# A change to a kernel

A Trainium2 kernel in raw Bass. Each change is traced through the code before it is run; then its result is given, and at the end why.

## The inputs

From the reference program:

~~~python
D_MODEL = 1024
BATCH = 1
SEQ = 512
DEPTH = 2
N_A_LAYERS = DEPTH // 2
N_B_LAYERS = DEPTH - N_A_LAYERS
PLE_DIM = 256
D_FF = 4 * D_MODEL
NORM_EPS = 1e-6
RWKV_HEAD = 64
RWKV_HEADS = D_MODEL // RWKV_HEAD
DECAY_LORA = max(32, int(round(D_MODEL ** 0.5 * 1.8 / 32)) * 32)
AAA_LORA = max(32, int(round(D_MODEL ** 0.5 * 1.8 / 32)) * 32)
GATE_LORA = max(32, int(round(0.6 * D_MODEL ** 0.8 / 32)) * 32)
GN_EPS = 64e-5
DIFF_HEAD = 64
DIFF_HEADS = D_MODEL // (2 * DIFF_HEAD)
DIFF_QK = DIFF_HEADS * 2 * DIFF_HEAD
DIFF_V = DIFF_HEADS * 2 * DIFF_HEAD
Q_BLOCK = 128
N_BUCKETS = 32
MAX_DIST = 128
kernel_name = "yoco_rwkv7_diffattn_hybrid"
_drawn_inputs = setup_inputs
def setup_inputs(seed: int = 0) -> dict:
    key = jax.random.key(seed)
    ks = iter(jax.random.split(key, 40))
    nrm = lambda shape, s: jax.random.normal(next(ks), shape, jnp.float32) * s
    uni = lambda shape, lo, hi: jax.random.uniform(next(ks), shape, jnp.float32, lo, hi)
    D, NA, NB = D_MODEL, N_A_LAYERS, N_B_LAYERS
    return {
        "x": nrm((BATCH, SEQ, D), 1.0),
        "p": nrm((DEPTH, BATCH, SEQ, PLE_DIM), 1.0),
        "norm_g": 1.0 + nrm((DEPTH, 3, D), 0.05),
        "mlp_w1": nrm((DEPTH, D, D_FF), D ** -0.5),
        "mlp_w2": nrm((DEPTH, D_FF, D), D_FF ** -0.5),
        "ple_w_up": nrm((DEPTH, PLE_DIM, D), PLE_DIM ** -0.5),
        "ple_w_gate": nrm((DEPTH, D, D), D ** -0.5),
        "rwkv_mix": uni((NA, 6, D), 0.0, 1.0),
        "rwkv_w_rkvo": nrm((NA, 4, D, D), D ** -0.5),
        "rwkv_w0": uni((NA, D), -4.0, 1.0),
        "rwkv_w1": nrm((NA, D, DECAY_LORA), D ** -0.5),
        "rwkv_w2": nrm((NA, DECAY_LORA, D), 0.5 * DECAY_LORA ** -0.5),
        "rwkv_a0": nrm((NA, D), 0.1),
        "rwkv_a1": nrm((NA, D, AAA_LORA), D ** -0.5),
        "rwkv_a2": nrm((NA, AAA_LORA, D), AAA_LORA ** -0.5),
        "rwkv_g1": nrm((NA, D, GATE_LORA), D ** -0.5),
        "rwkv_g2": nrm((NA, GATE_LORA, D), GATE_LORA ** -0.5),
        "rwkv_k_k": 0.85 + nrm((NA, D), 0.05),
        "rwkv_k_a": 1.0 + nrm((NA, D), 0.05),
        "rwkv_r_k": nrm((NA, RWKV_HEADS, RWKV_HEAD), 0.1),
        "rwkv_ln_w": 1.0 + nrm((NA, D), 0.05),
        "rwkv_ln_b": nrm((NA, D), 0.02),
        "kv_norm_g": 1.0 + nrm((D,), 0.05),
        "w_k_shared": nrm((D, DIFF_QK), D ** -0.5),
        "w_v_shared": nrm((D, DIFF_V), D ** -0.5),
        "k_norm_g": 1.0 + nrm((DIFF_HEAD,), 0.05),
        "diff_w_q": nrm((NB, D, DIFF_QK), D ** -0.5),
        "diff_q_norm_g": 1.0 + nrm((NB, DIFF_HEAD), 0.05),
        "diff_lam": nrm((NB, 4, DIFF_HEAD), 0.1),
        "diff_subln_g": 1.0 + nrm((NB, 2 * DIFF_HEAD), 0.05),
        "diff_w_o": nrm((NB, DIFF_V, D), DIFF_V ** -0.5),
        "rel_bias": nrm((N_BUCKETS, DIFF_HEADS), 0.5),
    }
def setup_inputs(seed=0):
    import zlib
    import numpy as np
    out = dict(_drawn_inputs(seed))
    spreads = {}
    factors = {'rwkv_w1': 2.931,
     'rwkv_w2': 2.918,
     'rwkv_a0': 2.71,
     'rwkv_k_k': 4.864,
     'rwkv_ln_b': 4.792,
     'kv_norm_g': 2.918,
     'k_norm_g': 5.953,
     'diff_q_norm_g': 5.622,
     'diff_lam': 7.351,
     'diff_subln_g': 3.316}
    for name, (base, spread) in spreads.items():
        noise = np.random.default_rng([zlib.crc32(name.encode()), seed]).standard_normal(out[name].shape)
        drawn = base * np.exp(spread * noise) if base else spread * noise
        out[name] = __import__('jax').numpy.asarray(drawn.astype(out[name].dtype))
    for name, factor in factors.items():
        out[name] = (out[name] * factor).astype(out[name].dtype)
    return out
~~~

## The kernel

This version passes the check below. Parts that the changes do not touch are left out, as marked.

~~~python
import math
from contextlib import ExitStack
import numpy as np
import concourse.bass as bass
from concourse import mybir
F32 = mybir.dt.float32
F32R = mybir.dt.float32r
ALU = mybir.AluOpType
ACT = mybir.ActivationFunctionType
AX = mybir.AxisListType
P = 128
D = 1024
S = 512
CT = D // P
TT = S // P
FF = 4 * D
PLE = 256
HD = 64
# ... lines 19 to 30 left out
NV = 20
MIX_R, MIX_W, MIX_K, MIX_V, MIX_A, MIX_G = range(6)
# ... lines 33 to 41 left out
C_END = C_SEG + S
# ... lines 43 to 87 left out
    def __call__(self, ins):
        self.mark(ins)
        self.wait()
N_W1, N_A1, N_G1, N_WA2, N_K, N_R, N_V, N_G2, N_WO = 0, 1, 2, 3, 4, 8, 12, 16, 17
L_MLP = (21, 74)
N_KS, N_VS, N_Q, N_DO = 58, 62, 66, 70
# ... lines 94 to 99 stand in the diff
          rwkv_w2, rwkv_a0, rwkv_a1, rwkv_a2, rwkv_g1, rwkv_g2, rwkv_k_k, rwkv_k_a, rwkv_r_k, rwkv_ln_w,
          rwkv_ln_b, kv_norm_g, w_k_shared, w_v_shared, k_norm_g, diff_w_q, diff_q_norm_g, diff_lam,
          diff_subln_g, diff_w_o, rel_bias, consts, out):
    bias_rows = nc.dram_tensor("bias_rows", [8, 640], F32, kind="Internal").ap()
    ctx = ExitStack()
    with ctx:
# ... lines 106 to 108 left out
        def at(name, offset, shape, dtype=F32):
            size = int(np.prod(shape[1:])) * 4
            assert offset + size <= slab_bytes, (name, offset, size)
            return nc.alloc_sbuf_tensor_at(name, shape, dtype, offset=base + offset)
        W_RAW, W_HI, W_LO, XH, XL, XX = 0, 16384, 32768, 49152, 65536, 81920
        ST, HIDH, HIDL, RSTD, TMP, CST = 98816, 180736, 186880, 193024, 195072, 203264
        wraw = at("wraw", W_RAW, [P, 2, 2048])
        whi = at("whi", W_HI, [P, 2, 2048], F32R)
        wlo = at("wlo", W_LO, [P, 2, 2048], F32R)
        xh = at("xh", XH, [P, CT, S], F32R)
        xl = at("xl", XL, [P, CT, S], F32R)
        X = at("X", XX, [P, CT, S + 4])
        lora_h = at("lora_h", HIDH, [P, 3, S], F32R)
# ... lines 122 to 127 stand in the diff
        PV = at("PV", CST + 4 * C_END, [P, CT, NV])
        small = at("small", CST + 4 * C_END + 4 * CT * NV, [P, 224])
        x_ss, x_rms = small[:, 4:8], small[:, 112:116]
        hv = small[:, 0:4]
        omka = small[:, 12:20]
        gC = small[:, 20:84]
        eps_n, eps_g, eps_0 = small[:, 84:85], small[:, 85:86], small[:, 86:87]
        lamf = small[:, 87:88]
        st_n, st_l, st_r = (small[:, 134 + 8 * k:142 + 8 * k] for k in range(3))
        lamw = small[:, 108:112]
        subg = small[:, 160:161]
        qk_gain = small[:, 161:162]
        one_col = small[:, 184:217]
        St = at("St", ST, [P, 5, CT, S])
        LW, R_, K_, A_, V_ = range(5)
        xtok = at("xtok", ST + 2 * 16384, [P, TT, D])
        vrows = at("vrows", ST + 3 * 16384, [NV, D])
        hrows = at("hrows", ST + 3 * 16384 + 4096, [3, P])
        xtok2 = at("xtok2", XX, [P, TT, D])
        gn_c = at("gn_c", ST + 3 * 16384, [P, C_HOT - C_CEN])
        head_sel, head_exp = gn_c[:, P:P + 48], gn_c[:, P + 48:]
        centre = at("centre", CST + 4 * C_END + 4 * CT * NV + 896, [P, P])
# ... lines 150 to 175 left out
        KT = at("KT", ST, [P, CT, S])
        QT = at("QT", ST + 16384, [P, CT, S])
        VT = at("VT", ST + 32768, [P, CT, TT, P])
        strip = at("strip", ST + 49152, [P, 8, S])
# ... lines 180 to 183 left out
        hot = at("hot", ST + 32768, [P, 640])
        relb = at("relb", ST + 32768 + 2560, [P, 8])
        bvec = at("bvec", ST + 32768 + 2624, [8, 640])
        lrow = at("lrow", HIDH + 4096, [P, 4, HD])
        q_last = [at("q14", HIDH + 4096, [P, S]), at("q15", HIDL + 4096, [P, S])]
        OT = at("OT", ST, [P, TT, D])
        O_BANK = (4, 5, 6, 7, 2, 3, 4, 5)
        pb = [ctx.enter_context(nc.psum_tensor(f"pb{i}", [P, S], F32)) for i in range(8)]
        ident = cst[:, C_ID:C_ID + P]
        even, odd = cst[:, C_EVEN:C_EVEN + 1], cst[:, C_ODD:C_ODD + 1]
        ex2 = cst[:, C_EX2:C_EX2 + P]
        bones = cst[:, C_BONES:C_BONES + P]
        ones = cst[:, C_ONES:C_ONES + P]
        tri = cst[:, None, C_TRS:C_TRS + 2 * CH].to_broadcast([P, QUAD, 2 * CH])
        dg_a = cst[:, None, C_DGA:C_DGA + BL].to_broadcast([P, NB, BL])
        dg_b = cst[:, None, C_DGB:C_DGB + BL].to_broadcast([P, NB, BL])
# ... lines 200 to 206 stand in the diff
            z_mm0 z_mm1 z_ev0 z_ev1 u_mm0 u_mm1 u_ev0 u_ev1 grown0 grown1 h_ev0 h_ev1
            y_mm0 y_mm1 y_ev0 y_ev1
            cen_in gn_sq gn_ps gn_rt gn_rs rows_0 rb_ps pr_rdy bon_ps bon_v y_fin x2_tr x2_cp
            hid_f hid_hi hid_rdy sq_rdy p_tr p_hi p_rdy sig upd far_row bv_mm bv_ev
            qk_sq qk_ps qk_rt qk_rs qk_n q_ps v_tr v_ev s_mm lg pexp rec scaled at_rdy at_tr at_ev o_mm o_cp o_sq o_ps o_rt o_rs ob_ps o_f
            fin_tr fin_ev""".split()
        sem = {n: ctx.enter_context(nc.semaphore(n)) for n in names}
        s = type("Sems", (), sem)
        s.x_in = [sem[f"x_in{t}"] for t in range(TT)]
# ... lines 216 to 218 left out
        def vec(c, v):
            return PV[:, c, v:v + 1]
# ... lines 221 to 224 left out
        ROWS = (slice(0, HD), slice(HD, P))
        SWAP = (slice(HD, P), slice(0, HD))
# ... lines 227 to 249 left out
        def _(sp):
            for t in range(TT):
                sp.dma_start(xtok[:, t, :], x[0, t * P:(t + 1) * P, :]).then_inc(s.x_in[t], 16)
            raw = (s.raw0, s.raw1)
            def slot_free(n):
                sp.wait_ge(s.w_lo, n - 1)
            def load(n, par, parts):
                for dst, src in parts:
                    sp.dma_start(dst, src).then_inc(raw[par], 16)
            r0 = wraw[:, 0, :]
            r1 = wraw[:, 1, :]
            def cols(r, w, k=CT):
                return r[:, 0:k * w].rearrange("p (k n) -> p k n", n=w)
            w1v = rwkv_w1[0].rearrange("(k p) n -> p k n", p=P)
# ... lines 264 to 275 stand in the diff
                        sp.wait_ge(s.w_lo, n0 + 2 * i + h - 1)
                        v = block_rows(w, 2 * i + h)
                        for q in range(2):
                            sp.dma_start(cols(wraw[:, (n0 + h) % 2, :], 256)[:, 4 * q:4 * q + 4, :],
                                         v[:, 4 * q:4 * q + 4, :]).then_inc(raw[(n0 + h) % 2], 16)
            def mlp(layer, n0):
                for half in range(2):
                    m0 = n0 + 16 * half
                    with sp.Fori(0, 4) as i:
                        for h in range(2):
                            sp.wait_ge(s.w_lo, m0 + 2 * i + h - 1)
                            v = block_rows(mlp_w1[layer], 8 * half + 2 * i + h)
                            for q in range(2):
                                sp.dma_start(cols(wraw[:, (m0 + h) % 2, :], 256)[:, 4 * q:4 * q + 4, :],
                                             v[:, 4 * q:4 * q + 4, :]).then_inc(raw[(m0 + h) % 2], 16)
                    m0 += 8
                    with sp.Fori(0, 4) as i:
                        for h in range(2):
                            sp.wait_ge(s.w_lo, m0 + 2 * i + h - 1)
                            rows = mlp_w2[layer][half * 2048 + h * 1024:half * 2048 + (h + 1) * 1024, :]
                            v = block_rows(rows, i)
                            for q in range(2):
                                sp.dma_start(cols(wraw[:, (m0 + h) % 2, :], 256)[:, 4 * q:4 * q + 4, :],
                                             v[:, 4 * q:4 * q + 4, :]).then_inc(raw[(m0 + h) % 2], 16)
                    if half == 0:
                        sp.wait_ge(s.hid_rdy, 32 * layer + 16)
                        sp.dma_start(ptok[:, :, :], p[layer, 0].rearrange("(t p) d -> p t d", p=P)).then_inc(s.p_in, 16)
            def up(layer, n):
                slot_free(n)
                v = ple_w_up[layer].rearrange("(k p) n -> p k n", p=P)
                dst = cols(wraw[:, n % 2, :], 1024, 2)
# ... lines 307 to 310 left out
            sp.wait_ge(s.bt_mm, HALF // 2)
            sp.dma_start(gn_c[:, :], consts[:, C_CEN:C_HOT]).then_inc(s.gnc_in, 16)
            for k in range(2):
                sp.wait_ge(s.y_mm[k], HALF)
            for t in range(TT):
                sp.dma_start(xtok2[:, t, :], x[0, t * P:(t + 1) * P, :]).then_inc(s.x2_in, 16)
            sp.wait_ge(s.inv_d, 4)
            sp.wait_ge(s.t5_mm, HALF)
            sp.wait_ge(s.tdg, HALF)
# ... lines 320 to 326 left out
            sp.wait_ge(s.bv_ev, 2)
            sp.dma_start(bias_rows, bvec[:, :]).then_inc(s.bvec_out, 16)
            sp.wait_ge(s.bvec_out, 16)
            for h in range(8):
                src = bass.AP(bias_rows.tensor, 640 * h, [[1, P], [1, S]])
                sp.dma_start(strip[:, h, :], src).then_inc(s.strip_in, 16)
# ... lines 333 to 338 left out
            for c in range(CT // 2):
                sp.wait_ge(s.fin_ev, 2 * (c + 1))
                sp.dma_start(out[0].rearrange("(t p) d -> p t d", p=P)[:, :, 256 * c:256 * (c + 1)],
                             OT[:, :, 256 * c:256 * (c + 1)]).then_inc(s.out_st, 16)
            sp.wait_ge(s.out_st, 16 * (CT // 2))
        @block.gpsimd
        def _(pool):
            for i, src in ((0, k_norm_g.rearrange("(o n) -> o n", o=1)), (1, diff_q_norm_g)):
# ... lines 347 to 352 stand in the diff
            pool.dma_start(centre[:, :], consts[:, C_CEN:C_CEN + P]).then_inc(s.cen_in, 16)
            def low(n, par, rng, first):
                pool.wait_ge(s.w_hi, n + 1)
                if not first:
                    pool.wait_ge(s.pe_step, 8 * (n - 1))
                if rng.stop == 2048:
                    front = slice(0, 1024)
                    pool.tensor_tensor(wlo[:, par, front], wraw[:, par, front], whi[:, par, front].bitcast(F32),
                                       ALU.subtract)
                    rng = slice(1024, 2048)
# ... lines 363 to 382 stand in the diff
            def even_blocks(q):
                pool.wait_ge(s.inv_d, 2 * (q // HALF) + 2)
                if q >= 2:
                    pool.wait_ge(s.u_mm[1], q - 1)
                pool.tensor_scalar(TiT[q % 2][:, :, 0:BL], inv_dt[q // HALF][:, QUAD * (q % HALF):QUAD * (q % HALF + 1), :],
# ... lines 388 to 402 left out
            low(N_G2, 0, slice(0, 2048), False)
# ... lines 404 to 425 left out
            lows(N_DO + 1, N_DO + 3)
            low(N_DO + 3, 1, slice(0, 2048), False)
            lows(L_MLP[1], L_MLP[1] + 32)
            low(L_MLP[1] + 32, 0, slice(0, 2048), False)
            lows(L_MLP[1] + 33, N_ALL)
        @block.tensor
        def _(pe):
            mm = pe.matmul
            def three(o, n, w, xs, first, last):
                (wh, wl), (ah, al) = w, xs
                mm(o, wh, ah, start=first, stop=False)
                mm(o, wh, al, start=False, stop=False)
                return mm(o, wl, ah, start=False, stop=last)
            def wslice(par, c0):
                return whi[:, par, c0:c0 + P], wlo[:, par, c0:c0 + P]
# ... lines 441 to 460 stand in the diff
                pe.wait_ge(s.acc, added(8 * norms[0]))
                mm(pb[bank][:, :], ones, tmp[:, 3, :], start=True, stop=True).then_inc(s.norm_ps, 1)
            def shared_total_six():
                norms[0] += 1
                pe.wait_ge(s.acc, PE_SUMS)
                mm(pb[4][:, :], ones, tmp[:, 3, :], start=True, stop=False)
            def shared_total_two():
                for m in range(2):
                    pe.wait_ge(s.sq_rdy, PE_SUMS + m + 1)
                    ins = mm(pb[4][:, :], ones, tmp[:, m, :], start=False, stop=m == 1)
                ins.then_inc(s.norm_ps, 1)
            def dense_block(n, par, pair, width=2, x_base=None, hook=None, rows=None):
                pe.wait_ge(s.w_lo, n + 1)
                for k in range(CT):
                    if x_base is not None:
                        pe.wait_ge(s.x_ready, x_base + k + 1)
                    if hook and k in hook:
                        hook[k]()
                    for m in range(width):
# ... lines 480 to 493 stand in the diff
                if g == 0:
                    pe.wait_ge(s.dense_a, 2)
                elif g == 1:
                    pe.wait_ge(s.dense_a, 4)
                else:
                    pe.wait_ge(s.dense_a, 4 + 2 * (g - 1))
                pair = 1 - g % 2
# ... lines 501 to 507 stand in the diff
                def f():
                    pe.wait_ge(s.kk_sq, c + 1)
                    j = c % 4
                    mm(pb[4 + c // 4][32 * j:32 * j + 32, :], bones[:, 0:P:4], tmp[:, c % 2, :], start=True, stop=True)\
                        .then_inc(s.kk_ps, 1)
                return f
            def kk_spread(c):
                def f():
# ... lines 516 to 518 left out
                    r = slice(32 * (c % 4), 32 * (c % 4) + 32)
                    mm(pb[(6, 7, 4)[c % 3]][:, :], ex2[r, :], rstd[r, :], start=True, stop=True).then_inc(s.kb_ps, 1)
                return f
            def b_score(q):
                def f():
                    c0, t = units_of(q)
                    if q == 0:
                        pe.wait_ge(s.prep, QUAD)
                        pe.wait_ge(s.dense_v, QUAD)
                        pe.wait_ge(s.kn, 7)
                    if q == HALF:
                        pe.wait_ge(s.prep, CT)
                        pe.wait_ge(s.dense_v, CT)
# ... lines 532 to 535 left out
                    if q == HALF + 2:
                        pe.wait_ge(s.dense_a, 36)
# ... lines 538 to 559 left out
            for t in range(12):
                if t < 2:
                    pe.wait_ge(s.dense_a, 18 + 2 * t)
                elif t < 6:
                    pe.wait_ge(s.dense_a, 20 + 2 * (t - 1))
                elif t < 10:
                    pe.wait_ge(s.dense_v, 2 * (t - 5))
                else:
                    pe.wait_ge(s.dense_a, 28 + 2 * (t - 9))
# ... lines 569 to 571 left out
            pe.wait_ge(s.dense_v, 8)
            def unit(h):
                return ident[ROWS[h], ROWS[h]]
            def kv_turn(b):
# ... lines 576 to 578 left out
                else:
                    pe.wait_ge(s.nl_raw, HALF)
                    pe.wait_ge(s.dense_a, 36)
# ... lines 582 to 892 left out
            def mlp(layer, n0, x_base, ev0):
                for half in range(2):
# ... lines 895 to 912 left out
                    with pe.Fori(0, 2) as i:
                        for g in range(2):
                            pe.wait_ge(s.dense_v, e + 2 * (2 * i + g) - 2)
                            for kb in range(2):
                                n = m0 + 4 * i + 2 * g + kb
                                par = (m0 + kb) % 2
# ... lines 919 to 969 left out
            def q_spread(i):
# ... lines 971 to 974 left out
                mm(pb[7 - i % 2][:, :], ex2[r, :], rstd[r, :], start=True, stop=True).then_inc(s.q_ps, 1)
# ... lines 976 to 980 left out
            def v_turn(i0):
                def f():
                    for i in (i0, i0 + 1):
                        pe.wait_ge(s.dense_v, 80 + i + 1)
# ... lines 985 to 990 left out
            for b in range(4):
                pe.wait_ge(s.dense_v, 72 + 2 * (b - 1))
                dense_block(N_KS + b, b % 2, b % 2, 2, X_KV if b == 0 else None,
                            {5: qk_total(2 * b - 2)} if b else {6: shared_total_six, 7: shared_total_two})
            for b in range(4):
                pe.wait_ge(s.dense_v, 80 + 2 * (b - 1))
                dense_block(N_VS + b, b % 2, b % 2, 2, None, {5: v_turn(2 * b - 2)} if b else {5: qk_total(6)})
            for b in range(4):
                pe.wait_ge(s.dense_v, 88 + 2 * (b - 1))
# ... lines 1000 to 1040 left out
            for i in range(32 + 5):
                if i < 2:
                    pe.wait_ge(s.dense_v, 94 + 2 * i)
# ... lines 1044 to 1072 left out
            for c in range(CT):
# ... lines 1074 to 1076 left out
                for t in range(TT):
                    ins = pe.transpose(pb[4 + c % 4][:, t * P:(t + 1) * P], X[:, c, t * P:(t + 1) * P], ident)
                ins.then_inc(s.fin_tr, 1)
        @block.scalar
        def _(act):
            A = act.activation
            raw = (s.raw0, s.raw1)
            act.dma_start(cst[:, 0:C_QUAR], consts[:, 0:C_QUAR]).then_inc(s.cst_in, 16)
            def row(a):
                return a.rearrange("(o n) -> o n", o=1)
            for dst, src in ((vrows[0:6, :], norm_g.rearrange("a b n -> (a b) n")), (vrows[6:7, :], row(kv_norm_g)),
                             (vrows[7:13, :], rwkv_mix[0]), (vrows[13:14, :], rwkv_w0), (vrows[14:15, :], rwkv_a0),
# ... lines 1089 to 1099 stand in the diff
                if gain is None:
                    A(xh[:, k, :], src, ACT.Copy).then_inc(s.x_hi, 1)
                else:
                    A(xh[:, k, :], src, ACT.Copy, scale=gain).then_inc(s.x_hi, 1)
# ... lines 1104 to 1145 stand in the diff
                A(dst[z], rstd[z, :], ACT.Copy, scale=0.0).then_inc(s.lora_hi, 1)
            act.wait_ge(s.pe_step, 24)
            for m in range(2):
                A(St[:, K_, m, :], pb[m][:, :], ACT.Sigmoid).then_inc(s.dense_a, 1)
            act.wait_ge(s.dense_a, 3)
            A(lora_h[:, 1, :], St[:, K_, 0, :], ACT.Copy).then_inc(s.lora_hi, 1)
# ... lines 1152 to 1158 stand in the diff
                    c = (2 * g + m) % 8
                    kind, bias = (LW, V_W0) if g < 4 else (A_, V_A0)
# ... lines 1161 to 1167 stand in the diff
            def kk_square(c):
                if c >= 2:
                    act.wait_ge(s.kk_ps, c - 1)
                act.wait_ge(s.dense_a, 20 + c + 1)
                A(tmp[:, c % 2, :], St[:, K_, c, :], ACT.Square, scale=vec(c, V_KK)).then_inc(s.kk_sq, 1)
            def kk_root(i):
# ... lines 1174 to 1176 left out
                A(rstd[:, :], pb[4 + i][:, :], ACT.Sqrt, bias=eps_0).then_inc(s.kk_rt, 1)
            def decays(c):
# ... lines 1179 to 1182 left out
                A((prep_a, prep_b)[c % 2][:, :], St[:, R_, c, :], ACT.Exp, scale=KAPPA).then_inc(s.exps, 1)
                A(gC[:, c * 8:(c + 1) * 8], St[:, R_, c, CH - 1:S:CH], ACT.Exp, scale=-KAPPA).then_inc(s.exps, 1)
                act.wait_ge(s.exps, 3 * c + 2)
                A(St[:, R_, c, :], St[:, R_, c, :], ACT.Exp, scale=-KAPPA).then_inc(s.exps, 1)
            def raw_scores(q):
                act.wait_ge(s.bs_mm, q + 1)
                A(NL[q // HALF][:, QUAD * (q % HALF):QUAD * (q % HALF + 1), :].rearrange("p u t -> p (u t)"),
                  pb[score_bank(q)][:, :], ACT.Copy).then_inc(s.nl_raw, 1)
            for t in range(12):
                n = N_K + t
                if t == 9:
                    act.wait_ge(s.prep, QUAD)
                    act.wait_ge(s.dense_v, QUAD)
                    act.wait_ge(s.x_ready, X_V + CT)
# ... lines 1197 to 1204 left out
                if t < 4 or t >= 8:
                    kind, c = (K_, 2 * t) if t < 4 else (V_, 2 * (t - 8))
                    act.wait_ge(s.pe_step, 8 * (n + 1))
                    for m in range(2):
                        A(St[:, kind, c + m, :], pb[2 * (1 - t % 2) + m][:, :], ACT.Copy).then_inc(s.dense_a, 1)
# ... lines 1210 to 1214 left out
                if t < 4:
                    if t == 0:
                        act.wait_ge(s.lam_s, 1)
                        A(lamw[:, 2:4], lamw[:, 0:2], ACT.Exp).then_inc(s.lam_e, 1)
# ... lines 1219 to 1252 left out
            def b_taken(q):
                if q < HALF:
# ... lines 1255 to 1258 left out
                    A(b_rows(q, 1), b_turned(q, 1), ACT.Copy).then_inc(s.bt_ev, 1)
            def lower_taken(q):
                if q < HALF:
# ... lines 1262 to 1264 left out
                    A(Xc[:, :, 0:BL], pb[FI][:, 0:P].rearrange("p (u t) -> p u t", t=BL), ACT.Copy, scale=odd).then_inc(s.xb_ev, 1)
# ... lines 1266 to 1272 left out
            def take_z(x, k):
# ... lines 1274 to 1279 left out
                A(flat(Zs[x]), pb[ZU[x]][:, 0:P], ACT.Copy).then_inc(s.z_ev[x], 1)
            def take_u(x, k):
# ... lines 1282 to 1284 left out
                A(flat(Us[x]), pb[ZU[x]][:, P:2 * P], ACT.Copy).then_inc(s.u_ev[x], 1)
# ... lines 1286 to 1395 left out
            def ple(layer, n, ni):
# ... lines 1397 to 1406 left out
                for b in range(4):
                    if layer == 0 and b == 3:
                        splits(V_KV, 8 * (n + 4), 0, 6)
                    for m in range(2):
                        c = 2 * b + m
                        act.wait_ge(s.dense_v, 64 + 88 * layer + c + 1)
# ... lines 1413 to 1425 left out
            def head_square(i):
                src = KT[:, i, :] if i < 8 else q_raw(i)
                act.wait_ge(s.dense_v, 72 + i + 1 if i < 8 else 88 + i - 8 + 1)
# ... lines 1429 to 1432 left out
                A(tmp[:, i % 2, :], src, ACT.Square).then_inc(s.qk_sq, 1)
            def head_root(i):
                act.wait_ge(s.qk_ps, i + 1)
                A(tmp[:, i % 2, :], pb[4 + i % 2][:, :], ACT.Sqrt, bias=eps_n, scale=1.0 / HD).then_inc(s.qk_rt, 1)
            def v_copy(i):
                act.wait_ge(s.v_tr, i + 1)
                A(VT[:, i, :, :].rearrange("p t v -> p (t v)"), pb[6 + i % 2][:, :], ACT.Copy).then_inc(s.v_ev, 1)
# ... lines 1440 to 1478 left out
            def attn_copy(i):
# ... lines 1480 to 1483 left out
                A(ATt[:, i % 2, 0:w], pb[4][:, 0:w], ACT.Copy).then_inc(s.at_ev, 1)
            def head_take(h):
# ... lines 1486 to 1488 left out
                A(QT[:, h, :], pb[5 + h % 2][:, :], ACT.Copy).then_inc(s.o_cp, 1)
# ... lines 1490 to 1494 left out
            A(rstd[:, :], pb[6][:, :], ACT.Sqrt, bias=eps_n, scale=1.0 / HD).then_inc(s.qk_rt, 1)
# ... lines 1496 to 1506 left out
            A(rstd[:, :], pb[7][:, :], ACT.Sqrt, bias=eps_n, scale=1.0 / P).then_inc(s.o_rt, 1)
            act.wait_ge(s.pe_step, 8 * N_DO)
            for h in range(8):
                act.wait_ge(s.o_f, h + 1)
                split_high(h, tmp[:, 2 + h % 2, :], None, None)
# ... lines 1512 to 1514 left out
            for c in range(CT):
                act.wait_ge(s.fin_tr, c + 1)
                A(OT[:, :, c * P:(c + 1) * P], pb[4 + c % 4][:, :].rearrange("p (t d) -> p t d", d=P), ACT.Copy)\
                    .then_inc(s.fin_ev, 1)
        @block.vector
        def _(dve):
            link = Link(dve, s.vec_link)
            tt, stt, ts = dve.tensor_tensor, dve.scalar_tensor_tensor, dve.tensor_scalar
            dve.memset(eps_n, NORM_EPS).then_inc(s.vec_link, 1)
            dve.memset(eps_g, GN_EPS).then_inc(s.vec_link, 1)
            link.n = 2
            dve.wait_ge(s.vec_link, 2)
            dve.memset(eps_0, 0.0).then_inc(s.small_set, 1)
# ... lines 1528 to 1545 stand in the diff
            link(ts(subg, hv[:, 2:3], 1.0 - LAMBDA_INIT, None, ALU.mult))
            def norm_finish(i):
                dve.wait_ge(s.norm_rt, i)
                link(dve.reciprocal(rstd[:, :], rstd[:, :]))
            def low(k, src, n):
                dve.wait_ge(s.x_hi, n + 1)
                tt(xl[:, k, :], src, xh[:, k, :].bitcast(F32), ALU.subtract).then_inc(s.x_ready, 1)
            def mixes(i, mix):
                ahead = 2 if i != 4 else 1
                def mixed(k):
                    if k >= 2 * ahead or i > 2:
                        dve.wait_ge(s.x_ready, 8 * i + max(k - 2 * ahead, -1) + 1)
                    stt(tmp[:, mix_place(i, k), :], St[:, V_, k, :], vec(k, V_MIX + mix), X[:, k, 4:4 + S], ALU.mult, ALU.add)\
                        .then_inc(s.mix_b, 1)
                for k in range(ahead):
                    mixed(k)
                for k in range(CT):
                    if k + ahead < CT:
                        mixed(k + ahead)
                    dve.wait_ge(s.mix_b, 8 * (i - 2) + k + 1)
                    low(k, tmp[:, mix_place(i, k), :], 8 * i + k)
            def lora_low(dst, high, src, r):
                z = slice(64, 128) if r == slice(0, 64) else slice(0, r.start)
# ... lines 1569 to 1583 stand in the diff
            dve.wait_ge(s.lora_hi, 5)
# ... lines 1585 to 1590 stand in the diff
                    dve.wait_ge(s.cst2_in, 16)
                    dve.wait_ge(s.lora_rdy, 7)
                    dve.wait_ge(s.pe_step, 8 * N_K)
                dve.wait_ge(s.dense_a, 4 + c + 1)
                dve.tensor_tensor_scan(St[:, R_, c, :], cst[:, C_SEG:C_SEG + S], St[:, LW, c, :], 0.0, ALU.mult, ALU.add)\
                    .then_inc(s.g_cum, 1)
# ... lines 1597 to 1599 left out
                tt((prep_a, prep_b)[c % 2][:, :], St[:, R_, c, :], St[:, LW, c, :], ALU.subtract).then_inc(s.g_cum, 1)
            def kk_invert(i):
                dve.wait_ge(s.kk_rt, i + 1)
                link(ts(rstd[:, :], rstd[:, :], 1e-12, None, ALU.max))
                dve.reciprocal(rstd[:, :], rstd[:, :]).then_inc(s.kk_rs, 1)
            def prep(c):
                lw, k, a = (St[:, kind, c, :] for kind in (LW, K_, A_))
                kn, pa, inv = tmp[:, 0, :], tmp[:, 1, :], (prep_a, prep_b)[c % 2][:, :]
                if c == 0:
                    dve.wait_ge(s.dense_a, 28)
# ... lines 1610 to 1612 left out
                if c == 6:
                    dve.wait_ge(s.x_ready, X_V + CT)
                dve.wait_ge(s.kb_ps, c + 1)
                stt(kn, k, vec(c, V_KK), pb[(6, 7, 4)[c % 3]][:, :], ALU.mult, ALU.mult).then_inc(s.kn, 1)
# ... lines 1617 to 1619 left out
                link.wait()
# ... lines 1621 to 1624 left out
                tt(k, k, inv, ALU.mult).then_inc(s.prep, 1)
            def r_tiles(b):
                dve.wait_ge(s.pe_step, 8 * (N_R + b + 1))
                for m in range(2):
                    c = 2 * b + m
                    dve.wait_ge(s.exps, 3 * c + 3)
                    tt(St[:, R_, c, :], St[:, R_, c, :], pb[2 * (1 - b % 2) + m][:, :], ALU.mult).then_inc(s.dense_v, 1)
# ... lines 1632 to 1653 left out
            dve.wait_ge(s.vec_link, link.n)
            lk = Link(dve, s.inv_lk)
            def block_pieces(hf, i):
                if i == 0:
                    dve.wait_ge(s.nl_raw, HALF * (hf + 1))
                    if hf == 0:
                        dve.wait_ge(s.w_lo, N_V + 3)
# ... lines 1661 to 1953 left out
            def logits(i):
# ... lines 1955 to 1957 left out
                bias = strip[:, h, 0:w]
                bias = bass.AP(bias.tensor, bias.offset + w - 1, [bias.ap[0], [-1, w]])
                for m in range(2):
                    k = 2 * (i % 4) + m
                    dve.wait_ge(s.s_mm, 2 * i + m + 1)
                    dve.tensor_tensor_reduce(out=Lg[i % 4][:, m, 0:w], in0=pb[2 * (i % 2) + m][:, 0:w], in1=bias,
                                             scale=-1.0, scalar=3.0e38, op0=ALU.add, op1=ALU.min,
# ... lines 1965 to 2027 left out
~~~

## The check

Each version is built for the chip and then run in the instruction-level simulator with its race detector on. The run must end, and the outputs must be finite and agree with the reference within bounds. A version can fail by a data race, a semaphore race, a deadlock, NaN or inf, wrong values, a read of memory that it has not written, or a refusal by the build. The simulator fills memory that was never written with NaN and refuses most reads of bytes that still belong to an earlier tile.

## Change 1, to the kernel above

~~~diff
--- before.py
+++ after.py
@@ -94,6 +94,7 @@
 N_ALL = 111
 X_W, X_A, X_G, X_K, X_R, X_V, X_Y, X_M0, X_P0, X_KV, X_Q, X_O, X_M1, X_P1 = (8 * i for i in range(14))
 PE_SUMS = 22
+DX_POOL = 5
 def added(i):
     return i if i <= PE_SUMS else max(PE_SUMS, i - 2)
 def trunk(nc, x, p, norm_g, mlp_w1, mlp_w2, ple_w_up, ple_w_gate, rwkv_mix, rwkv_w_rkvo, rwkv_w0, rwkv_w1,
@@ -122,6 +123,9 @@
         lora_l = at("lora_l", HIDL, [P, 3, S], F32R)
         rate_h = at("rate_h", ST + 2 * 16384 + 4 * 2048, [P, S], F32R)
         rate_l = at("rate_l", ST + 2 * 16384 + 5 * 2048, [P, S], F32R)
+        wa_raw = at("wa_raw", ST + 16384 + 6 * 2048, [P, 1024])
+        wa_h = at("wa_h", ST + 2 * 16384 + 2 * 2048, [P, 1024], F32R)
+        wa_l = at("wa_l", ST + 2 * 16384 + 6 * 2048, [P, 1024], F32R)
         rstd = at("rstd", RSTD, [P, S])
         tmp = at("tmp", TMP, [P, 4, S])
         cst = at("cst", CST, [P, C_END])
@@ -200,7 +204,7 @@
         tri_r = cst[:, None, C_TRS + CH:C_TRS + 2 * CH].to_broadcast([P, QUAD, CH])
         names = """gnc_in raw0 raw1 w_hi w_lo pe_step cst_in cst2_in x_in0 x_in1 x_in2 x_in3 rows_in hrows_in x2_in p_in lam_in hot_in
             rel_in bvec_out strip_in out_st x_tr x_sq x_rt x_rs x_dg dx par_tr par_ev small_set gains lam_s lam_e
-            h_ready x_edge mix_b x_hi x_ready acc norm_ps norm_rt dense_a dense_v act_link vec_link pool_link
+            h_ready h_act wa_in x_edge mix_b x_hi x_ready dx_v acc norm_ps norm_rt dense_a dense_v act_link vec_link pool_link
             w_mix lora_hi lora_rdy g_cum dec exps kk_sq kk_ps kk_rt kk_rs kb_ps kn prep
             bs_mm nl_raw nl_mask inv_ld inv_lk inv_d tdg
             x_unit kv_mm kv_ev bt_mm bt_ev lo_ev vz0 vz1 vb0 vb1 ks_mm ll_ev x5_mm xb_ev t5_mm tt_ev
@@ -264,12 +268,10 @@
             a1v = rwkv_a1[0].rearrange("(k p) n -> p k n", p=P)
             g1v = rwkv_g1[0].rearrange("(k p) n -> p k n", p=P)
             load(0, 0, [(cols(r0, P)[:, :, 0:64], w1v), (cols(r0, P)[:, :, 64:128], a1v)])
-            load(1, 1, [(cols(r1, P)[:, :, 0:64], w1v), (cols(r1, P)[:, :, 64:128], a1v)])
-            slot_free(2)
-            load(2, 0, [(cols(r0, 256)[:, :, 0:128], g1v[:, :, 0:128]),
-                        (cols(r0, 256)[:, :, 128:256], g1v[:, :, 32:160])])
-            slot_free(3)
-            load(3, 1, [(r1[0:64, 0:1024], rwkv_w2[0]), (r1[64:128, 0:1024], rwkv_a2[0])])
+            load(2, 1, [(cols(r1, 256)[:, :, 0:128], g1v[:, :, 0:128]),
+                        (cols(r1, 256)[:, :, 128:256], g1v[:, :, 32:160])])
+            sp.dma_start(wa_raw[0:64, :], rwkv_w2[0]).then_inc(s.wa_in, 16)
+            sp.dma_start(wa_raw[64:128, :], rwkv_a2[0]).then_inc(s.wa_in, 16)
             def square(w, n0):
                 with sp.Fori(0, 2) as i:
                     for h in range(2):
@@ -347,6 +349,7 @@
                 for h in range(2):
                     pool.dma_start(hrows[i:i + 1, h * HD:(h + 1) * HD], src).then_inc(s.hrows_in, 16)
             pool.dma_start(hrows[2:3, :], diff_subln_g).then_inc(s.hrows_in, 16)
+            pool.wait_ge(s.x_in[TT - 1], 16)
             pool.dma_start(lrow[:, :, :], bass.AP(diff_lam.tensor, diff_lam.offset, [[0, P], [HD, 4], [1, HD]]))\
                 .then_inc(s.lam_in, 16)
             pool.dma_start(cst[:, C_QUAR:C_END], consts[:, C_QUAR:C_END]).then_inc(s.cst2_in, 16)
@@ -363,20 +366,20 @@
                 pool.tensor_tensor(wlo[:, par, rng], wraw[:, par, rng], whi[:, par, rng].bitcast(F32),
                                    ALU.subtract).then_inc(s.w_lo, 1)
             low(0, 0, slice(0, 1024), True)
-            for k in range(CT):
-                pool.wait_ge(s.h_ready, k + 1)
+            for k in range(DX_POOL):
+                pool.wait_ge(s.h_act if k % 2 else s.h_ready, k // 2 + 1)
                 if k == 0:
                     pool.wait_ge(s.x_edge, 1)
                 pool.tensor_tensor(St[:, V_, k, :], X[:, k, 3:3 + S], X[:, k, 4:4 + S], ALU.subtract).then_inc(s.dx, 1)
-            low(1, 1, slice(0, 1024), True)
-            low(2, 0, slice(0, 2048), False)
-            low(3, 1, slice(0, 1024), False)
             def lows(n0, n1):
                 assert (n1 - n0) % 2 == 0
                 with pool.Fori(0, (n1 - n0) // 2) as i:
                     for h in range(2):
                         low(n0 + 2 * i + h, (n0 + h) % 2, slice(0, 2048), False)
-            lows(N_K, N_V + 4)
+            pool.wait_ge(s.w_lo, N_K + 1)
+            pool.wait_ge(s.pe_step, 24)
+            low(N_K + 1, 1, slice(0, 2048), True)
+            lows(N_K + 2, N_V + 4)
             link = Link(pool, s.pool_link)
             pool.wait_ge(s.pe_step, 8 * N_G2)
             pool.tensor_copy(Xc[:, :, BL:CH], cst[:, None, C_QUAR:C_QUAR + BL].to_broadcast([P, QUAD, BL])).then_inc(s.x_unit, 1)
@@ -441,20 +444,25 @@
             def xs(k):
                 return xh[:, k, :], xl[:, k, :]
             pe.wait_ge(s.cst_in, 16)
-            pe.wait_ge(s.x_dg, TT)
-            for c in range(CT):
-                if c == 1:
+            def input_turn(c, t):
+                return mm(pb[c][:, t * P:(t + 1) * P], xtok[:, t, c * P:(c + 1) * P], rstd[:, t * P:(t + 1) * P],
+                          start=True, stop=True)
+            for t in range(TT):
+                pe.wait_ge(s.x_dg, t + 1)
+                if t == 2:
                     pe.wait_ge(s.rows_in, 160)
                     for k in range(CT):
                         pe.transpose(pb[7][:, k * NV:(k + 1) * NV], vrows[:, k * P:(k + 1) * P], ident[0:NV, 0:NV])
                     pe.wait_ge(s.hrows_in, 80)
                     pe.transpose(pb[7][:, CT * NV:CT * NV + 3], hrows[:, :], ident[0:3, 0:3]).then_inc(s.par_tr, 1)
-                if c == 7:
-                    pe.wait_ge(s.par_ev, 2)
-                for t in range(TT):
-                    ins = mm(pb[c][:, t * P:(t + 1) * P], xtok[:, t, c * P:(c + 1) * P], rstd[:, t * P:(t + 1) * P],
-                             start=True, stop=True)
-                ins.then_inc(s.x_tr, 1)
+                for c in range(CT - 1):
+                    ins = input_turn(c, t)
+                    if t == TT - 1:
+                        ins.then_inc(s.x_tr, 1)
+            pe.wait_ge(s.par_ev, 2)
+            for t in range(TT):
+                ins = input_turn(CT - 1, t)
+            ins.then_inc(s.x_tr, 1)
             norms = [0]
             def norm_total(bank):
                 norms[0] += 1
@@ -480,14 +488,16 @@
                         ins = three(pb[2 * pair + m][:, :], n, wslice(par, k * P * width + m * P), xs(k),
                                     k == 0, k == CT - 1)
                     ins.then_inc(s.pe_step, 1)
-            pe.wait_ge(s.h_ready, 3)
+            pe.wait_ge(s.h_ready, 2)
+            pe.wait_ge(s.x_ready, 3)
             for n, x_base in ((N_W1, X_W), (N_A1, X_A)):
                 pe.wait_ge(s.w_lo, n + 1)
                 for k in range(CT):
                     pe.wait_ge(s.x_ready, x_base + k + 1)
-                    three(pb[2][:, :], n, wslice(n, k * P), xs(k), n == N_W1 and k == 0, n == N_A1 and k == CT - 1)\
+                    three(pb[2][:, :], n, wslice(0, 1024 * n + k * P), xs(k), n == N_W1 and k == 0, n == N_A1 and k == CT - 1)\
                         .then_inc(s.pe_step, 1)
-            dense_block(2, 0, 0, 2, X_G)
+            pe.wait_ge(s.h_act, 1)
+            dense_block(2, 1, 0, 2, X_G)
             pe.wait_ge(s.w_lo, 4)
             pe.wait_ge(s.lora_rdy, 4)
             for g in range(8):
@@ -501,7 +511,7 @@
                 low_rank = (lora_h[:, 0, :], lora_l[:, 0, :]) if g < 4 else (rate_h[:, :], rate_l[:, :])
                 for m in range(2):
                     c = (2 * g + m) % 8
-                    w = (whi[:, 1, c * P:(c + 1) * P], wlo[:, 1, c * P:(c + 1) * P])
+                    w = (wa_h[:, c * P:(c + 1) * P], wa_l[:, c * P:(c + 1) * P])
                     ins = three(pb[2 * pair + m][:, :], 3, w, low_rank, True, True)
                 ins.then_inc(s.pe_step, 1)
             def kk_total(c):
@@ -1089,11 +1099,10 @@
                              (vrows[15:16, :], rwkv_k_k), (vrows[16:17, :], rwkv_k_a), (vrows[17:18, :], rwkv_ln_w),
                              (vrows[18:19, :], rwkv_ln_b), (vrows[19:20, :], rwkv_r_k.rearrange("o h n -> o (h n)"))):
                 act.dma_start(dst, src).then_inc(s.rows_in, 16)
-            def high(n, par, rng=slice(0, 2048), first=False):
-                act.wait_ge(raw[par], 16 * (n - par) + 32)
-                if not first:
-                    act.wait_ge(s.pe_step, 8 * (n - 1))
-                A(whi[:, par, rng], wraw[:, par, rng], ACT.Copy).then_inc(s.w_hi, 1)
+            def high(n, par, steps=None):
+                act.wait_ge(raw[par], 16 * (n - par))
+                act.wait_ge(s.pe_step, 8 * (n - 1) if steps is None else steps)
+                A(whi[:, par, :], wraw[:, par, :], ACT.Copy).then_inc(s.w_hi, 1)
             def split_high(k, src, gain, free):
                 if free is not None:
                     act.wait_ge(s.pe_step, free + k + 1)
@@ -1104,42 +1113,47 @@
             def norm_root(i):
                 act.wait_ge(s.norm_ps, i)
                 A(rstd[:, :], pb[4][:, :], ACT.Sqrt, bias=eps_n, scale=1.0 / D).then_inc(s.norm_rt, 1)
+            act.wait_ge(s.small_set, 1)
+            A(small[0:1, 180:181], small[0:1, 84:85], ACT.Sqrt)
             for t in range(TT):
                 act.wait_ge(s.x_in[t], 16)
                 if t >= 2:
                     act.wait_ge(s.x_sq, t - 1)
                 A(tmp[:, 2 * (t % 2):2 * (t % 2) + 2, :].rearrange("p a b -> p (a b)"), xtok[:, t, :], ACT.Square,
                   accum_out=x_ss[:, t:t + 1]).then_inc(s.x_sq, 1)
-            act.wait_ge(s.x_sq, TT)
-            act.wait_ge(s.small_set, 1)
-            A(x_rms, x_ss, ACT.Sqrt, bias=eps_n, scale=1.0 / D).then_inc(s.x_rt, 1)
-            high(0, 0, slice(0, 1024), True)
+                act.wait_ge(s.x_sq, t + 1)
+                A(x_rms[:, t:t + 1], x_ss[:, t:t + 1], ACT.Sqrt, bias=eps_n, scale=1.0 / D).then_inc(s.x_rt, 1)
             act.wait_ge(s.par_ev, 1)
-            for c in range(CT + 1):
-                if c < CT:
-                    act.wait_ge(s.x_tr, c + 1)
-                    A(X[:, c, 4:4 + S], pb[c][:, :], ACT.Copy, scale=vec(c, V_N00)).then_inc(s.h_ready, 1)
-                if c:
-                    act.wait_ge(s.h_ready, c)
-                    split_high(c - 1, X[:, c - 1, 4:4 + S], None, None)
-                if c == 6:
-                    act.wait_ge(s.w_mix, 2)
-                    high(1, 1, slice(0, 1024), True)
+            for c in range(CT):
+                act.wait_ge(s.x_tr, c + 1)
+                A(xh[:, c, :], pb[c][:, :], ACT.Copy, scale=vec(c, V_N00)).then_inc(s.x_hi, 1)
+                if c % 2:
+                    A(X[:, c, 4:4 + S], pb[c][:, :], ACT.Copy, scale=vec(c, V_N00)).then_inc(s.h_act, 1)
+                if c == 1:
+                    act.wait_ge(s.raw0, 32)
+                    A(whi[:, 0, 0:1024], wraw[:, 0, 0:1024], ACT.Copy).then_inc(s.w_hi, 1)
+            act.wait_ge(s.w_mix, 2)
+            A(whi[:, 0, 1024:2048], wraw[:, 0, 1024:2048], ACT.Copy).then_inc(s.w_hi, 1)
             for k in range(CT):
-                act.wait_ge(s.dx, k + 1)
+                act.wait_ge(s.dx, k + 1 if k < DX_POOL else DX_POOL)
+                if k >= DX_POOL:
+                    act.wait_ge(s.dx_v, k - DX_POOL + 1)
                 split_high(k, St[:, V_, k, :], None, 0)
+                if k == 3:
+                    act.wait_ge(s.raw1, 32)
+                    A(whi[:, 1, :], wraw[:, 1, :], ACT.Copy).then_inc(s.w_hi, 1)
+            act.wait_ge(s.wa_in, 32)
+            A(wa_h[:, :], wa_raw[:, :], ACT.Copy).then_inc(s.w_hi, 1)
             def mix_high(i, k, free):
                 act.wait_ge(s.mix_b, 8 * (i - 2) + k + 1)
                 split_high(k, tmp[:, mix_place(i, k), :], None, free)
             def mixes(i, free):
                 for k in range(CT):
                     mix_high(i, k, free)
-            high(2, 0)
             mixes(2, 8 * 1)
             act.wait_ge(s.pe_step, 16)
             A(rstd[0:64, :], pb[2][0:64, :], ACT.Tanh).then_inc(s.dense_a, 1)
             A(rstd[64:128, :], pb[2][64:128, :], ACT.Copy).then_inc(s.dense_a, 1)
-            high(3, 1, slice(0, 1024))
             act.wait_ge(s.dense_a, 2)
             for dst, r, z in ((lora_h[:, 0, :], slice(0, 64), slice(64, 128)), (rate_h[:, :], slice(64, 128), slice(0, 64))):
                 A(dst[r], rstd[r, :], ACT.Copy).then_inc(s.lora_hi, 1)
@@ -1152,7 +1166,7 @@
             act.wait_ge(s.dense_a, 4)
             A(lora_h[0:96, 2, :], St[0:96, K_, 1, :], ACT.Copy, scale=0.0).then_inc(s.lora_hi, 1)
             A(lora_h[96:128, 2, :], St[96:128, K_, 1, :], ACT.Copy).then_inc(s.lora_hi, 1)
-            high(4, 0)
+            high(4, 0, 16)
             for g in range(8):
                 act.wait_ge(s.pe_step, 24 + g + 1)
                 for m in range(2):
@@ -1161,7 +1175,7 @@
                     A(St[:, kind, c, :], pb[2 * (1 - g % 2) + m][:, :], ACT.Sigmoid, bias=vec(c, bias))\
                         .then_inc(s.dense_a, 1)
                 mix_high(3, g, 8 * 2)
-            high(5, 1)
+            high(5, 1, 24)
             def decay_before(c):
                 act.wait_ge(s.g_cum, 2 * c + 2)
                 A(St[:, LW, c, :], (prep_a, prep_b)[c % 2][:, :], ACT.Exp, scale=-KAPPA).then_inc(s.dec, 1)
@@ -1528,18 +1542,16 @@
             dve.memset(X[:, :, 0:4], 0.0).then_inc(s.x_edge, 1)
             link(dve.memset(one_col, 0.0))
             link(dve.memset(one_col[:, 1:2], 1.0))
-            dve.wait_ge(s.lam_in, 16)
-            link(tt(lrow[:, 0:2, :], lrow[:, 0:4:2, :], lrow[:, 1:4:2, :], ALU.mult))
-            dve.tensor_reduce(lamw[:, 0:2], lrow[:, 0:2, :], AX.X, ALU.add).then_inc(s.lam_s, 1)
-            dve.wait_ge(s.x_rt, 1)
-            dve.reciprocal(x_rms, x_rms).then_inc(s.x_rs, 1)
-            dve.wait_ge(s.x_rs, 1)
             dve.wait_ge(s.cst_in, 16)
             for t in range(TT):
+                if t == 3:
+                    dve.wait_ge(s.par_tr, 1)
+                    dve.tensor_copy(PV[:, :, :], pb[7][:, 0:CT * NV].rearrange("p (c v) -> p c v", v=NV)).then_inc(s.par_ev, 1)
+                    dve.tensor_copy(hv[:, 0:3], pb[7][:, CT * NV:CT * NV + 3]).then_inc(s.par_ev, 1)
+                dve.wait_ge(s.x_rt, t + 1)
+                dve.reciprocal(x_rms[:, t:t + 1], x_rms[:, t:t + 1]).then_inc(s.x_rs, 1)
+                dve.wait_ge(s.x_rs, t + 1)
                 ts(rstd[:, t * P:(t + 1) * P], ident, x_rms[:, t:t + 1], None, ALU.mult).then_inc(s.x_dg, 1)
-            dve.wait_ge(s.par_tr, 1)
-            dve.tensor_copy(PV[:, :, :], pb[7][:, 0:CT * NV].rearrange("p (c v) -> p c v", v=NV)).then_inc(s.par_ev, 1)
-            dve.tensor_copy(hv[:, 0:3], pb[7][:, CT * NV:CT * NV + 3]).then_inc(s.par_ev, 1)
             dve.wait_ge(s.par_ev, 2)
             link(ts(omka, PV[:, :, V_KA], -1.0, 1.0, ALU.mult, ALU.add))
             link(ts(qk_gain, hv[:, 1:2], HD ** -0.5, hv[:, 0:1], ALU.mult, ALU.mult))
@@ -1569,15 +1581,45 @@
                 tt(dst[r], src[r], high[r].bitcast(F32), ALU.subtract).then_inc(s.lora_rdy, 1)
                 if z.stop:
                     ts(dst[z], src[z], 0.0, None, ALU.mult).then_inc(s.lora_rdy, 1)
-            dve.wait_ge(s.raw1, 32)
-            for m, mix in ((0, MIX_W), (1, MIX_A)):
-                w = wraw[:, 1, 0:CT * P].rearrange("p (k c) -> p k c", c=P)[:, :, 64 * m:64 * m + 64]
-                tt(w, w, PV[:, :, V_MIX + mix:V_MIX + mix + 1].to_broadcast([P, CT, 64]), ALU.mult).then_inc(s.w_mix, 1)
+            def weight_low(n, dst, src, high):
+                dve.wait_ge(s.w_hi, n + 1)
+                if n == 1:
+                    dve.wait_ge(s.w_lo, 1)
+                tt(dst, src, high.bitcast(F32), ALU.subtract).then_inc(s.w_lo, 1)
+            def weight_mixes():
+                dve.wait_ge(s.raw0, 32)
+                for m, mix in ((0, MIX_W), (1, MIX_A)):
+                    w, mixed = (wraw[:, 0, 1024 * j:1024 * j + 1024].rearrange("p (k c) -> p k c", c=P)[:, :, 64 * m:64 * m + 64]
+                                for j in range(2))
+                    tt(mixed, w, PV[:, :, V_MIX + mix:V_MIX + mix + 1].to_broadcast([P, CT, 64]), ALU.mult).then_inc(s.w_mix, 1)
             for k in range(CT):
-                low(k, X[:, k, 4:4 + S], k)
+                if k % 2 == 0:
+                    dve.wait_ge(s.x_tr, k + 1)
+                    ts(X[:, k, 4:4 + S], pb[k][:, :], vec(k, V_N00), None, ALU.mult).then_inc(s.h_ready, 1)
+                dve.wait_ge(s.x_hi, k + 1)
+                stt(xl[:, k, :], pb[k][:, :], vec(k, V_N00), xh[:, k, :].bitcast(F32), ALU.mult, ALU.subtract).then_inc(s.x_ready, 1)
+                if k == 3:
+                    weight_mixes()
+            for k in range(DX_POOL, CT):
+                if k % 2:
+                    dve.wait_ge(s.h_act, k // 2 + 1)
+                else:
+                    dve.wait_ge(s.h_ready, k // 2 + 1)
+                tt(St[:, V_, k, :], X[:, k, 3:3 + S], X[:, k, 4:4 + S], ALU.subtract).then_inc(s.dx_v, 1)
+            weight_low(1, wlo[:, 0, 1024:2048], wraw[:, 0, 1024:2048], whi[:, 0, 1024:2048])
             for k in range(CT):
+                if k < DX_POOL:
+                    dve.wait_ge(s.dx, k + 1)
+                else:
+                    dve.wait_ge(s.dx_v, k - DX_POOL + 1)
                 low(k, St[:, V_, k, :], CT + k)
+                if k == 4:
+                    weight_low(2, wlo[:, 1, :], wraw[:, 1, :], whi[:, 1, :])
+            weight_low(3, wa_l[:, :], wa_raw[:, :], wa_h[:, :])
             mixes(2, MIX_G)
+            dve.wait_ge(s.lam_in, 16)
+            link(tt(lrow[:, 0:2, :], lrow[:, 0:4:2, :], lrow[:, 1:4:2, :], ALU.mult))
+            dve.tensor_reduce(lamw[:, 0:2], lrow[:, 0:2, :], AX.X, ALU.add).then_inc(s.lam_s, 1)
             dve.wait_ge(s.lora_hi, 4)
             lora_low(lora_l[:, 0, :], lora_h[:, 0, :], rstd[:, :], slice(0, 64))
             lora_low(rate_l[:, :], rate_h[:, :], rstd[:, :], slice(64, 128))
@@ -1585,6 +1627,8 @@
             lora_low(lora_l[:, 1, :], lora_h[:, 1, :], St[:, K_, 0, :], slice(0, 128))
             dve.wait_ge(s.lora_hi, 7)
             lora_low(lora_l[:, 2, :], lora_h[:, 2, :], St[:, K_, 1, :], slice(96, 128))
+            dve.wait_ge(s.pe_step, 16)
+            weight_low(4, wlo[:, 0, :], wraw[:, 0, :], whi[:, 0, :])
             mixes(3, MIX_K)
             def log_decays(c):
                 if c == 0:
~~~

### Trace

1. The diff, hunk by hunk.
 - `DX_POOL = 5` splits the eight shift differences between Pool (0 to 4) and DVE (5 to 7).
 - New tiles `wa_raw` (St slots R_ 6,7), `wa_h` (K_ 2,3) and `wa_l` (K_ 6,7), 4096 bytes each.
 - New semaphores `h_act`, `wa_in`, `dx_v`.
 - SP: the second w1/a1 load is dropped, g1 goes to parity 1, and w2/a2 go to `wa_raw`.
 - Pool: it waits on `x_in[3]` before the `lrow` DMA, and lows 1 to 4 leave it.
 - PE: input turns run t-major, with new waits before `pb[2]` and `pb[0..1]` are reused.
 - ACT: per-tile root, `xh` straight from PSUM, odd `X` columns, and a new order of highs.
 - DVE: per-tile reciprocal, even `X` columns, `xl` from PSUM, weight lows 1 to 4, and the `lrow` work moved behind `mixes(2, MIX_G)`.

2. New tiles. K_ spans ST+32768 to ST+49152, which is also `xtok`. `wa_h` takes +4096 to +8192, `rate_h` and `rate_l` +8192 to +12288, and `wa_l` +12288 to +16384, so they are disjoint. `xtok` is last read by the PE turns. ACT writes `wa_h` after waiting `x_tr` 8, and DVE writes `wa_l` after `w_hi` 4, which follows. `wa_raw` is filled by two DMAs, one semaphore, waited at the full 32. The R_ scans come later on DVE, which last reads `wa_raw`, behind its wait for `pe_step` 32, which PE reaches only after waiting `w_lo` 4; ACT's read precedes `w_hi` 4, on which DVE waits.

3. Weight counts. Who increments `w_lo`? Pool gives 1. DVE's `weight_low(1)` waits `w_lo` 1, then gives 2, 3, 4 and, for n=4, 5. Pool waits `w_lo` 5 before low(5), so the two engines alternate under waits. `w_hi` comes only from ACT: `c == 1` gives 1, the second half 2, `k == 3` 3, `wa_h` 4, `high(4,0,16)` 5. Raw counts: raw0 reaches 32, then 64 for n=4, and `16 * (4 - 0)` is 64. raw1 reaches 32, then 64 for n=5, and `16 * (5 - 1)` is 64. SP's n=4 load waits `w_lo` 3, by which both reads of parity 0 are over; n=5 waits 4.

4. Overwrites of whi/wlo. `pe_step` runs 8, 16, 24, then 32 after the eight groups. `high(4,0,16)` and DVE's `pe_step` 16 cover both uses of parity 0. `high(5,1,24)` and Pool's `pe_step` 24 cover the g1 block. low(6) waits 40, the end of block 4.

5. PSUM reuse on PE. `pb[2]` is rewritten after `h_ready` 2 (k=0,2) and `x_ready` 3; the latter follows `x_hi` 3, so ACT's read is over too. `pb[0]` and `pb[1]` wait `h_act` 1 and a later `x_ready`. The parameter transposes in `pb[7]` precede its own turns, which wait `par_ev` 2. These orders hold.

6. Two readers of one bank. For c=0, ACT reads `pb[0]` in `A(xh[:, c, :], pb[c]...)` on `x_tr` 1. DVE reads the same bank in `ts(X[:, k, 4:4 + S], pb[k][:, :]...)`, also on `x_tr` 1. Neither waits for the other. For c=1, ACT's `X` copy reads `pb[1]` after `x_hi` 2 is posted, while DVE's `stt` reads `pb[1]` on that same count. The Trainium skill's PSUM page says that ScalarE and VectorE reading one bank and quadrant at once raise a collision, reads against reads included. No printed line separates them. Whether the simulator counts a read against a read is not settled by the printed lines, so this remains a second candidate.

7. Shift differences. Pool takes k=0..4, waiting `h_act` for odd and `h_ready` for even k at `k // 2 + 1`: k=4 waits `h_ready` 3, k=3 `h_act` 2. Column k needs only its own X plus the zero edge, since the shift is along tokens. DVE takes 5, 6, 7 with `h_act` 3, `h_ready` 4, `h_act` 4. `x_edge` is a wait only on Pool, but the memset is DVE's own and lies far ahead, behind many waits. ACT and DVE wait `dx` and `dx_v` with matching counts.

8. The moved `lrow` work. `lrow` is at HIDH + 4096, `[P, 4, 64]`, 1024 bytes. `lora_h` is at HIDH, `[P, 3, 512]`, 2048 bytes per plane, so plane 2 starts at HIDH + 4096. `lrow` is therefore exactly `lora_h[:, 2, 0:256]`. The old code multiplied and reduced `lrow` before `x_rs`, hence before anything downstream of the input turns. What orders it now?

9. DVE's sequence: `mixes(2, MIX_G)` ends with the low that brings `x_ready` to 24. Then it waits `lam_in` 16, runs `tt(lrow[:, 0:2, :], ...)` through `link`, and runs the reduce that posts `lam_s`.
 ACT's sequence: `pe_step` 16, the Tanh and Copy, four `lora_hi` copies, `pe_step` 24, two sigmoids, `dense_a` 3, plane 1, `dense_a` 4, then `A(lora_h[0:96, 2, :], ...)` and `A(lora_h[96:128, 2, :], ...)`.
 `pe_step` 24 comes from `dense_block(2, 1, 0, 2, X_G)`, which waits `w_lo` 3 and `x_ready` up to 24. Both are posted by DVE before the `lam_in` wait. `dense_a` 3 and 4 are ACT's own.

10. Does another wait close it? ACT waits `lam_s` only at `t == 0` of the later projection loop, after the plane-2 writes. `lora_rdy` is waited by PE, and only for the group products; ACT sees those at `pe_step` 25, again after plane 2. Pool's new `x_in[3]` wait only delays the issue of the DMA. So ACT's plane-2 writes have no order with DVE's read and in-place write of `lrow`. They also have no order with the `lrow` DMA, whose only waiter is DVE. Normally DVE finishes first, as PE still has the last g1 products to do, so values would likely be right; but nothing enforces it.

11. Remaining places. `small[0:1, 180:181]` lies outside the named columns (161 and 184 are its neighbours), and `eps_n` is set before `small_set`. `x_rms` columns are rooted, inverted and used under per-t counts. The transposed parameters at t=2 need `ident`, under `cst_in`.

12. Weighing. The first bytes at fault by certainty are `lrow` against `lora_h[:, 2, :]`: two engines and a DMA touch them with no semaphore path, on every schedule. The two-engine reads of `pb[c]` come earlier in time and would be the same kind of failure if counted. Counters, slots and values otherwise close, so a data race is the forecast.

Verdict before the run: it fails with a data race (chance of passing: 7 in 100).

### Result

The version failed with a data race.

~~~text
PsumBankConflict: PSUM bank conflict (core 0): Activation READ(pb0) and the earlier DVE READ(pb0) both use PSUM bank 0, partitions 0-31, and nothing orders them: the earlier instruction is DVE instruction #20 and engine Activation is only synchronized with DVE instructions through #16.
Prior Instruction I-10739 : DVE TensorScalarPtr wait:S[x_tr]>=1 out=[dt.float32@X_54_set+4:[[4128, 128], [1, 512]]] in=[dt.float32@pb0_set:[[512, 128], [1, 512]], dt.float32@PV_65_set:[[160, 128], [1, 1]]] op0=AluOpType.mult reverse0=False op1=AluOpType.bypass reverse1=False apply_transpose=False is_tensor_scalar_addr=False is_scalar_tensor_tensor=False is_tensor_tensor_scan=False negate_second_output=False  update:S[h_ready]++1
Current Instruction I-8591 : ACT Activation wait:S[x_tr]>=1 out=[dt.float32r@xh_52_set:[[4096, 128], [1, 512]]] in=[dt.float32@pb0_set:[[512, 128], [1, 512]], 0, dt.float32@PV_65_set:[[160, 128], [1, 1]], 0] func=ActivationFunctionType.Copy  update:S[x_hi]++1
~~~

## Trying a fix

Step 6: DVE #20 (I-10739, posting `h_ready`) and Activation I-8591 (posting `x_hi`) read `pb0` on `x_tr` 1, Activation being synchronized only through DVE #16. Waits on `x_hi` and `h_act` cure both parities. Step 10's `lrow` overlap also gets its missing `lam_s` wait.

~~~diff
--- before.py
+++ after.py
@@ -1165,4 +1165,5 @@
             A(lora_h[:, 1, :], St[:, K_, 0, :], ACT.Copy).then_inc(s.lora_hi, 1)
             act.wait_ge(s.dense_a, 4)
+            act.wait_ge(s.lam_s, 1)
             A(lora_h[0:96, 2, :], St[0:96, K_, 1, :], ACT.Copy, scale=0.0).then_inc(s.lora_hi, 1)
             A(lora_h[96:128, 2, :], St[96:128, K_, 1, :], ACT.Copy).then_inc(s.lora_hi, 1)
@@ -1595,7 +1596,9 @@
             for k in range(CT):
                 if k % 2 == 0:
-                    dve.wait_ge(s.x_tr, k + 1)
+                    dve.wait_ge(s.x_hi, k + 1)
                     ts(X[:, k, 4:4 + S], pb[k][:, :], vec(k, V_N00), None, ALU.mult).then_inc(s.h_ready, 1)
                 dve.wait_ge(s.x_hi, k + 1)
+                if k % 2:
+                    dve.wait_ge(s.h_act, k // 2 + 1)
                 stt(xl[:, k, :], pb[k][:, :], vec(k, V_N00), xh[:, k, :].bitcast(F32), ALU.mult, ALU.subtract).then_inc(s.x_ready, 1)
                 if k == 3:
~~~

DVE now reads each `pb[k]` only after ACT's last read of it, and ACT writes plane 2 after DVE has finished with `lrow`. No cycle appears: ACT's `x_hi` and `h_act` do not wait for DVE's reads in that loop, and `lam_s` needs only ACT work already issued. No count or space changes. A further race in the reordered weight path or in left-out lines remains the main risk. Chance of passing: 80 in 100.

The patched version passed the check.

The pass confirms that the patched waits order the two readers of each `pb[k]`; the patched version was not run on a chip. It cures the fault and keeps the change, giving up the overlap of both engines' reads of one bank, even or odd. For the even banks ACT could instead wait `h_ready` before the `xh` copies; the odd banks would still need an order of their own, such as the `h_act` wait, and no run tried this. The `lam_s` wait closes the `lrow` path by the printed code, but no run tested that hunk alone.

## Why change 1 failed

The deciding rule is on the Trainium skill's PSUM page: two engines may not access one bank and quadrant together, reads against reads included. It measured ScalarE-read with VectorE-read colliding on 20 of 20 executes when the streams overlapped, mostly with wrong data, so a chip is exposed too. Before the change only ACT read these input turns from PSUM; DVE's `low` took `X` from SBUF.

The trace in hindsight. The forecast of a data race was right, but its first-ranked cause was not the reported one. Step 6 had the exact pair and the PSUM rule, yet left it "a second candidate"; the result settles that the simulator counts a read against a read. Step 12 ranks wrongly in "The first bytes at fault by certainty are `lrow` against `lora_h[:, 2, :]`": the pair reported is on `pb0`. Step 10 is false in saying that `lora_rdy` is waited by PE "and only for the group products": DVE also has `dve.wait_ge(s.lora_rdy, 7)`, which does not order ACT and leaves the conclusion as it was. The `lrow` hazard of steps 8 to 10 follows from the printed waits but was not run alone.

To carry over. When a change lets a second engine read a PSUM bank directly, check that the two readers are ordered with each other, not only each with the matmul: a shared wait such as `x_tr` lets both start at once, and accesses of two engines that overlap in time in one bank and 32-partition quadrant collide, reads against reads included.
